# Two-layer network: convolution, windowed attention, pooling mixer and gated FFNs

A Trainium2 kernel in Tile, and a series of changes to it. Each change is traced through the code, then its result is given.

The kernel runs 1088 token columns in three column blocks of 384, 384 and 320 through a convolution-plus-attention mixer, a gated FFN, a pooling mixer and a second gated FFN. Weights arrive one [128, 1024] unit at a time in the order of `UNITS`; `W.take` pops them in code order, and three slots, six once the `wb` pool is added after attention, rotate except those in `W.kept`. Each product with a weight unit is three F32R matmuls on high and low parts, summed in PSUM. PE issues in code order because of `manual_schedule`, while the other engines may be reordered under the tracked dependencies and slot counts. `later` holds closures that the next `flush`, called at the end of every `mm3`, emits, so the place of a norm's matmul on PE depends on which `flush` runs it.

## The inputs

The reference program's inputs, by name, type and shape:

~~~text
x_prompt: float32 [1, 1024, 1024]
x_sample: float32 [8, 8, 1024]
cache_conv: float32 [1, 8, 30, 512]
cache_k: float32 [1, 8, 128, 2, 64]
cache_v: float32 [1, 8, 128, 2, 64]
state_pool: float32 [1, 8, 15, 1024]
norm_mix: float32 [2, 1024]
norm_ffn: float32 [2, 1024]
w_in: float32 [1, 1024, 1792]
q_norm: float32 [1, 64]
k_norm: float32 [1, 64]
sinks: float32 [1, 8]
w_dw: float32 [1, 31, 512]
b_dw: float32 [1, 512]
conv_norm_g: float32 [1, 512]
conv_norm_b: float32 [1, 512]
w_out: float32 [1, 1024, 1024]
w_pool: float32 [1, 4, 256, 256]
pool_scale: float32 [1, 1024]
w_gate: float32 [2, 1024, 2816]
w_up: float32 [2, 1024, 2816]
w_down: float32 [2, 2816, 1024]
~~~

## The kernel

This version passes the check below.

~~~python
from collections import deque
from contextlib import ExitStack
import numpy as np
import concourse.bass as bass
import concourse.tile as tile
from concourse import mybir
from concourse.masks import make_identity
F32 = mybir.dt.float32
F32R = mybir.dt.float32r
BF16 = mybir.dt.bfloat16
AF = mybir.ActivationFunctionType
ALU = mybir.AluOpType
PSUM = bass.MemoryType.PSUM
P = 128
D = 1024
KT = D // P
SEQ = 1024
DEC = 8
NS = DEC * DEC
FF = 2816
FT = FF // P
CW = 31
HALO = CW - 1
CT = 4
HD = 64
NH = 8
WIN = 128
PB = 15
RMS_EPS = 1e-6
LN_EPS = 1e-5
NEG = -1e30
C0 = (0, 384, 768)
CWID = (384, 384, 320)
NC = 3
PC = (384, 384, 256)
HALF = (slice(0, 64), slice(64, 128))
IN_FIRST = ['a0', 'g0', 'k', 'a1', 'g1', 'v', 'q0', 'q1', 'q2', 'q3']
IN_FILL = ['a2', 'g2', 'a3', 'g3']
NB = 2
APART = (0, 3)
HEAD = (0, 2)
TAIL = (2, 0)
PRE = (False, True, True)
SS_PE = (False, True, True)
DELAY = (1, 1, 2)
LATE = (False, False, False)
SQ_EARLY = (True, False, False)
EXTS_LATE = False
NT = 6
LAG = 4000.0
NORM_DVE = 0
CONV_LOW = 3000
POOL_LOW = 300
PRM = {}
def _prm_layout():
    at = 0
    for name, n in (('norm_mix', 2 * KT), ('norm_ffn', 2 * KT), ('pool_scale', KT), ('w_dw', CT * CW), ('b_dw', CT),
                    ('cn_g', CT), ('cn_b', CT), ('qg', 1), ('kg', 1), ('sinks', NH), ('sink_rows', 1), ('rcnt', 4 * 16)):
        PRM[name] = at
        at += n
    return at
NPRM = _prm_layout()
def _plan(layer):
    def mid(f):
        return [(n, layer, j) for j in range(f, f + NB) for n in ('gate', 'up')] + [('down', layer, j) for j in range(f, f + NB)]
    def apart(f, n, early):
        u, before = [], []
        for i in list(range(n)) * NC:
            g = f + i * NB
            gu = [(m, layer, j) for j in range(g, g + NB) for m in ('gate', 'up')]
            if early and i == 0:
                u += before + gu
            else:
                u += gu[:2] + before + gu[2:]
            before = [('down', layer, j) for j in range(g, g + NB)]
        return u + before
    h, t = HEAD[layer], TAIL[layer]
    u = apart(0, h, True) if h else []
    u, before = u[:len(u) - NB], u[len(u) - NB:]
    last = FT - t * NB
    for f in range(h * NB, last, NB):
        m = mid(f)
        u += m[:2] + before + m[2:]
        before = []
    if t:
        u += apart(last, t, False)
    return u
def _units():
    u = [('in', n) for n in IN_FIRST + IN_FILL]
    u += [('out', k) for k in range(KT)]
    first = _plan(0)
    return u + first[:-NB] + [('pool', 0), ('pool', 1)] + first[-NB:] + _plan(1)
UNITS = _units()
def r32(ap):
    return ap.bitcast(F32)
class Paced:
    def __init__(self, engine, rate, fixed):
        self.engine, self.rate, self.fixed, self.t = engine, rate, fixed, 0.0
    def __getattr__(self, name):
        f = getattr(self.engine, name)
        def call(*a, **k):
            if name in ('matmul', 'transpose'):
                src = k.get('rhs', k.get('in_'))
                n = 1
                for d in (src.shape[1:] if name == 'matmul' else [P]):
                    n *= d
                self.t += n / 2.4 * (1 if src.dtype == F32R else 4) + 3
            else:
                n = 1
                for d in (k['out'] if 'out' in k else a[0]).shape[1:]:
                    n *= d
                self.t += n * self.rate + self.fixed
            return f(*a, **k)
        return call
class Weights:
    def __init__(self, nc, w_ap, raw_pool):
        self.nc, self.w, self.raw = nc, w_ap, raw_pool
        self.slots, self.kept = deque(), []
        self.loaded, self.next, self.ahead = deque(), 0, 1
    def add_pool(self, pool, n, name):
        self.slots.extend((pool, f"{name}{i}") for i in range(n))
    def load(self, convert=True):
        nc = self.nc
        if self.next >= len(UNITS):
            return
        slot = self.slots.popleft()
        pool, nm = slot
        raw = self.raw.tile([P, 1024], F32, tag="raw", name="raw")
        hi = pool.tile([P, 1024], F32R, tag=nm + "h", name="whi")
        lo = pool.tile([P, 1024], F32R, tag=nm + "l", name="wlo")
        nc.sync.dma_start(out=raw, in_=self.w[self.next])
        unit = UNITS[self.next]
        scale = 0.5 if unit[0] == 'in' and unit[1][0] == 'a' else 1.0
        if unit[0] != 'pool':
            self.slots.append(slot)
        else:
            self.kept.append(slot)
        self.loaded.append((hi, lo))
        self.next += 1
        def conv():
            self.S.activation(hi, raw, AF.Copy, scale=scale)
            if scale == 1.0:
                self.V.tensor_tensor(lo, raw, r32(hi), ALU.subtract)
            else:
                self.V.scalar_tensor_tensor(lo, raw, scale, r32(hi), ALU.mult, ALU.subtract)
        if not convert:
            return conv
        conv()
    def release(self):
        self.slots.extend(self.kept)
        self.kept = []
    def take(self, n):
        while len(self.loaded) < n + self.ahead and self.next < len(UNITS):
            self.load()
        return [self.loaded.popleft() for _ in range(n)]
class Act:
    def __init__(self, pool, c):
        w = CWID[c]
        self.hi, self.lo = [None, None], [None, None]
        for h in range(2):
            self.hi[h] = pool.tile([P, 4, w], F32R, tag=f"xh{c}{h}", name=f"xh{c}{h}")
            self.lo[h] = pool.tile([P, 4, w], F32R, tag=f"xl{c}{h}", name=f"xl{c}{h}")
    def __call__(self, kt):
        return self.hi[kt // 4][:, kt % 4, :], self.lo[kt // 4][:, kt % 4, :]
def body(tc, I, O):
    with ExitStack() as ctx:
        ctx.enter_context(tc.manual_schedule(engines={mybir.EngineType.PE}))
        _body(ctx, tc, I, O)
def _body(ctx, tc, I, O):
    nc = tc.nc
    V, S, T, G = Paced(nc.vector, 1.04, 65), Paced(nc.scalar, 0.85, 190), Paced(nc.tensor, 0, 0), nc.gpsimd
    cp = ctx.enter_context(tc.tile_pool(name="const", bufs=1))
    xp = ctx.enter_context(tc.tile_pool(name="xp", bufs=1))
    tp = ctx.enter_context(tc.tile_pool(name="tp", bufs=1))
    wraw = ctx.enter_context(tc.tile_pool(name="wraw", bufs=2))
    wa = ctx.enter_context(tc.tile_pool(name="wa", bufs=1))
    ps = ctx.enter_context(tc.tile_pool(name="ps", bufs=7, space=PSUM))
    st = ctx.enter_context(tc.tile_pool(name="st", bufs=1, space=PSUM))
    W = Weights(nc, I['w'], wraw)
    W.V, W.S = V, S
    W.add_pool(wa, 3, "wa")
    prm = cp.tile([P, NPRM], F32, name="prm")
    def pcol(name, i=0, n=1):
        return prm[:, PRM[name] + i:PRM[name] + i + n]
    def tmp():
        return tp.tile([P, 384], F32, tag="t", bufs=NT, name="t")
    def small(n):
        return tp.tile([P, 8], F32, tag="sm", bufs=8, name="sm")[:, :n]
    def bank():
        return ps.tile([P, 512], F32, tag="ps", name="ps")
    def sbank():
        return st.tile([P, 512], F32, tag="st", name="st")
    later, bg = [], deque()
    def flush():
        todo, later[:] = list(later), []
        for f in todo:
            f()
        pump()
    def behind(n, f):
        later.append(f if n == 0 else lambda: behind(n - 1, f))
    def pump(slack=0.0):
        while bg and V.t < T.t + slack:
            bg.popleft()()
        V.t = max(V.t, T.t - LAG)
    def low(n):
        return tc.high_priority(offset=-n)
    def mm3(out, pairs):
        n = len(pairs)
        for i, ((wh, wl), (xh, xl)) in enumerate(pairs):
            T.matmul(out=out, lhsT=wh, rhs=xh, start=i == 0, stop=False)
            T.matmul(out=out, lhsT=wh, rhs=xl, start=False, stop=False)
            T.matmul(out=out, lhsT=wl, rhs=xh, start=False, stop=i == n - 1)
        flush()
    def wcol(u, k):
        cs = slice(k * P, (k + 1) * P)
        return u[0][:, cs], u[1][:, cs]
    def split(dst, src):
        S.activation(dst[0], src, AF.Copy)
        V.tensor_tensor(dst[1], src, r32(dst[0]), ALU.subtract)
    def split_scaled(dst, src, g):
        S.activation(dst[0], src, AF.Identity, scale=g)
        V.scalar_tensor_tensor(dst[1], src, g, r32(dst[0]), ALU.mult, ALU.subtract)
    def rsqrt_of(r, p, w, e, then=None):
        r0 = tp.tile([P, 384], F32, tag="r0", bufs=1, name="r0")[:, :w]
        ev = (RMS_EPS, LN_EPS)[e]
        S.activation(r0, p, AF.Abs_reciprocal_sqrt, scale=-2.0, bias=eps[:, e:e + 1])
        S.activation(r, r0, AF.Square)
        def newton():
            V.scalar_tensor_tensor(r, p, -0.5 * ev, r, ALU.add, ALU.mult)
            V.scalar_tensor_tensor(r, r, 1.5, r0, ALU.add, ALU.mult)
            if then is not None:
                then()
        later.append(newton)
    class Norm:
        def __init__(self, c, tag="ss"):
            self.c, self.w, self.n, self.tag = c, CWID[c], 0, tag
        def feed(self, src):
            if self.n == 0:
                self.sum = tp.tile([P, 384], F32, tag=self.tag, bufs=1, name="ss")[:, :self.w]
                S.activation(self.sum, src, AF.Square)
            else:
                q = tmp()[:, :self.w]
                S.activation(q, src, AF.Square)
                V.tensor_tensor(self.sum, self.sum, q, ALU.add)
            self.n += 1
        def on_pe(self, src):
            b = bank()[:, :self.w]
            for kt in range(KT):
                q = tmp()[:, :self.w]
                S.activation(q, src[:, kt, :], AF.Square)
                T.matmul(out=b, lhsT=ones_d, rhs=q, start=kt == 0, stop=kt == KT - 1)
            self.rs = tp.tile([P, 384], F32, tag=f"rs{self.c}", bufs=1, name="rs")[:, :self.w]
            rsqrt_of(self.rs, b, self.w, 0)
        def finish(self, then=None):
            self.rs = tp.tile([P, 384], F32, tag=f"rs{self.c}", bufs=1, name="rs")[:, :self.w]
            b = sbank()[:, :self.w]
            T.matmul(out=b, lhsT=ones_d, rhs=self.sum, start=True, stop=True)
            rsqrt_of(self.rs, b, self.w, 0, then)
    conv = tc.tile_pool(name="conv", bufs=1, side="right")
    cvp = conv.__enter__()
    acc = [cvp.tile([P, SEQ + NS], F32, tag=f"acc{i}", name=f"acc{i}") for i in range(CT)]
    convx = tc.tile_pool(name="convx", bufs=2, side="right")
    cxp = convx.__enter__()
    X = [Act(xp, c) for c in range(NC)]
    norms = [None] * NC
    Y = [None] * NC
    kv_pool = tc.tile_pool(name="kv", bufs=1)
    kvp = kv_pool.__enter__()
    kz = kvp.tile([P, 2, SEQ + NS], F32, name="kz")
    v_tok = kvp.tile([P, 9, P], F32, name="v_tok")
    x0_pool = tc.tile_pool(name="x0", bufs=1)
    x0p = x0_pool.__enter__()
    ones_d = cp.tile([P, P], F32, name="ones_d")
    V.memset(ones_d, -0.5 / D)
    eps = cp.tile([P, 2], F32, name="eps")
    V.memset(eps[:, 0:1], RMS_EPS)
    V.memset(eps[:, 1:2], LN_EPS)
    ones_h = cp.tile([P, P], F32, name="ones_h")
    V.memset(ones_h, 0.0)
    V.memset(ones_h[0:HD, 0:HD], -0.5 / HD)
    V.memset(ones_h[HD:P, HD:P], -0.5 / HD)
    ident = cp.tile([P, P], F32, name="ident")
    make_identity(nc, ident)
    ones_v = cp.tile([P, P], F32, name="ones_v")
    V.memset(ones_v, -0.5 / 512)
    x0, w0 = [], []
    for c in range(NC):
        x0.append(x0p.tile([P, KT, CWID[c]], F32, tag=f"x0{c}", name=f"x0{c}"))
        for k in range(0, KT, 2):
            nc.sync.dma_start(out=x0[c][:, k:k + 2, :], in_=I[f'x{c}'][:, k:k + 2, :])
            if c == 0 and k == 0:
                G.dma_start(out=prm, in_=I['prm'])
            if c == 0 and k in (0, 4, 6):
                w0.append(W.load(False))
    G.memset(kz[HD:P, 0, :], 0.0)
    G.memset(kz[0:HD, 1, :], 0.0)
    for kt in range(KT):
        if kt in (1, 4):
            w0.pop(0)()
        split_scaled(X[0](kt), x0[0][:, kt, :], pcol('norm_mix', kt))
    def squares(c):
        norms[c] = Norm(c)
        if not SS_PE[c]:
            for kt in range(KT):
                norms[c].feed(x0[c][:, kt, :])
    def measure(c):
        def scale():
            for kt in range(KT):
                V.tensor_tensor(x0[c][:, kt, :], x0[c][:, kt, :], norms[c].rs, ALU.mult)
                split_scaled(X[c](kt), x0[c][:, kt, :], pcol('norm_mix', kt))
        if SS_PE[c]:
            norms[c].on_pe(x0[c])
        else:
            norms[c].finish()
        if PRE[c]:
            later.append(scale)
    def scaled(b, c):
        if PRE[c]:
            return b
        t = tmp()[:, :CWID[c]]
        V.tensor_tensor(t, b, norms[c].rs, ALU.mult)
        return t
    V.tensor_scalar(pcol('qg'), pcol('qg'), HD ** -0.5, None, ALU.mult)
    def conv_taps(ct, e, es, t0, t1, then=None):
        s = acc[ct][:, SEQ:].rearrange("p (b t) -> p b t", b=DEC)
        left[ct] += CW
        def tap(k):
            left[ct] -= 1
            wk = pcol('w_dw', ct * CW + k)
            todo = [(acc[ct][:, t0:t1], e[:, t0 + k:t1 + k])]
            if t1 == SEQ:
                todo.append((s, es[:, :, k:k + DEC]))
            for dst, src in todo:
                if k == 0:
                    V.tensor_scalar(dst, src, wk, pcol('b_dw', ct), ALU.mult, ALU.add)
                else:
                    V.scalar_tensor_tensor(dst, src, wk, dst, ALU.mult, ALU.add)
        for k in range(CW):
            bg.append(lambda k=k: tap(k))
        if then is not None:
            bg.append(then)
    ln_done = [False] * NC
    left = [0] * CT
    def take_y(c):
        if Y[c] is None:
            Y[c] = Act(xp, c)
    def ln_start(c):
        w = CWID[c]
        cs = slice(C0[c], C0[c] + w)
        mb = bank()[:, :w]
        for ct in range(CT):
            T.matmul(out=mb, lhsT=ones_v, rhs=acc[ct][:, cs], start=ct == 0, stop=ct == CT - 1)
        def center():
            sqs = []
            for ct in range(CT):
                V.scalar_tensor_tensor(acc[ct][:, cs], mb, 2.0, acc[ct][:, cs], ALU.mult, ALU.add)
                sq = tmp()[:, :w]
                S.activation(sq, acc[ct][:, cs], AF.Square)
                sqs.append(sq)
            later.append(lambda: var(sqs))
        def var(sqs):
            vb = bank()[:, :w]
            for ct in range(CT):
                T.matmul(out=vb, lhsT=ones_v, rhs=sqs[ct], start=ct == 0, stop=ct == CT - 1)
            r = tp.tile([P, 384], F32, tag="r", bufs=1, name="r")[:, :w]
            rsqrt_of(r, vb, w, 1, lambda: out(r))
        def out(r):
            ts = []
            take_y(c)
            for ct in range(CT):
                t = tmp()[:, :w]
                V.tensor_tensor(t, acc[ct][:, cs], r, ALU.mult)
                S.activation(t, t, AF.Silu, scale=pcol('cn_g', ct), bias=pcol('cn_b', ct))
                ts.append(t)
            for ct in range(CT):
                split(Y[c](4 + ct), ts[ct])
            ln_done[c] = True
        later.append(center)
    def project(u, c):
        b = bank()[:, :CWID[c]]
        mm3(b, [(wcol(u, k), X[c](k)) for k in range(KT)])
        return b
    class Glu:
        def __init__(self, ct):
            self.ct = ct
            while ct > 1 and left[ct - 2]:
                if bg:
                    bg.popleft()()
                else:
                    flush()
            self.e = cxp.tile([P, HALO + SEQ], F32, tag="ext", bufs=2, name="ext")
            self.es = cxp.tile([P, DEC, HALO + DEC], F32, tag="exts", bufs=2, name="exts")
            V.memset(self.e[:, 0:HALO], 0.0)
            G.dma_start(out=self.es[:, :, 0:HALO], in_=I['cconv'][:, ct])
            self.u = W.take(2)
        def a(self, c):
            self.b = project(self.u[0], c)
        def g(self, c):
            b, bg_ = self.b, project(self.u[1], c)
            if self.ct == 0 and c == 0:
                measure(0)
            later.append(lambda: self.out(c, b, bg_))
        def out(self, c, b, bg_):
            e, es, w = self.e, self.es, CWID[c]
            th = tmp()[:, :w]
            S.activation(th, scaled(bg_, c), AF.Tanh, scale=0.5)
            ar = scaled(b, c)
            pump(1300.0)
            V.scalar_tensor_tensor(e[:, HALO + C0[c]:HALO + C0[c] + PC[c]], th[:, :PC[c]], 1.0, ar[:, :PC[c]], ALU.add, ALU.mult)
            if c == 2:
                V.scalar_tensor_tensor(es[:, :, HALO:], th[:, 256:320].rearrange("p (b t) -> p b t", b=DEC), 1.0,
                                       ar[:, 256:320].rearrange("p (b t) -> p b t", b=DEC), ALU.add, ALU.mult)
            if self.ct in APART:
                conv_taps(self.ct, e, es, C0[c], C0[c] + PC[c],
                          (lambda: later.append(lambda: ln_start(c))) if self.ct == 3 else None)
            elif c == 2:
                conv_taps(self.ct, e, es, 0, SEQ)
            if c == 2:
                G.dma_start(out=O['conv_p'][:, self.ct], in_=e[:, SEQ:])
                G.dma_start(out=O['conv_s'][:, self.ct], in_=es[:, :, DEC:])
    def head_norm(b, c, dsts, g):
        w = CWID[c]
        us, sq = scaled(b, c), tmp()[:, :w]
        S.activation(sq, us, AF.Square)
        def fin():
            m = sbank()[:, :w]
            T.matmul(out=m, lhsT=ones_h, rhs=sq, start=True, stop=True)
            r = tp.tile([P, 384], F32, tag="r", bufs=1, name="r")[:, :w]
            def out():
                for rows, dst in dsts:
                    V.scalar_tensor_tensor(dst, us[rows], g[rows], r[rows], ALU.mult, ALU.mult)
            rsqrt_of(r, m, w, 0, out)
        later.append(fin)
    def values(b, c):
        w = CWID[c]
        if PRE[c]:
            vt = tmp()[:, :w]
            S.activation(vt, b, AF.Copy)
        else:
            vt = scaled(b, c)
        if c == 2:
            G.dma_start(out=O['v_p'], in_=vt[:, 128:256])
            G.dma_start(out=O['v_s'], in_=vt[:, 256:320])
        def fin():
            tb = bank()
            nf = PC[c] // P
            for j in range(nf):
                T.transpose(out=tb[:, j * P:(j + 1) * P], in_=vt[:, j * P:(j + 1) * P], identity=ident)
            S.activation(v_tok[:, 3 * c:3 * c + nf, :], tb[:, :nf * P].rearrange("p (j d) -> p j d", d=P), AF.Copy)
            if c == 2:
                tb = bank()
                T.transpose(out=tb[0:NS, 0:P], in_=vt[:, 256:320], identity=ident)
                S.activation(v_tok[0:NS, 8, :], tb[0:NS, 0:P], AF.Copy)
        later.append(fin)
    def heads(name, u, c):
        b = project(u, c)
        w, o = CWID[c], C0[c]
        if name == 'k':
            head_norm(b, c, [(HALF[kv], kz[HALF[kv], kv, o:o + w]) for kv in range(2)], pcol('kg'))
        elif name == 'v':
            values(b, c)
        else:
            head_norm(b, c, [(slice(0, P), q_sb[:, int(name[1]), o:o + w])], pcol('qg'))
    gl = Glu(0)
    u, = W.take(1)
    for c in range(NC):
        gl.a(c)
        if c == 0:
            squares(0)
        if c + 1 < NC and SQ_EARLY[c + 1]:
            squares(c + 1)
        gl.g(c)
        if c + 1 < NC and not SQ_EARLY[c + 1]:
            squares(c + 1)
        if c + 1 < NC and not LATE[c + 1]:
            measure(c + 1)
        if c == 0:
            w0.pop(0)()
        heads('k', u, c)
        if c + 1 < NC and LATE[c + 1]:
            measure(c + 1)
            flush()
    flush()
    x0_pool.__exit__(None, None, None)
    att = tc.tile_pool(name="att", bufs=1)
    ap = att.__enter__()
    q_sb = ap.tile([P, 4, SEQ + NS], F32, name="q_sb")
    bias = ap.tile([P, NH, 2 * P], BF16, name="bias")
    bias_s = ap.tile([P, 4, 192], BF16, name="bias_s")
    for i in range(2):
        bt = ap.tile([P, 4, 256], F32, tag="P", bufs=2, name="P")
        nc.sync.dma_start(out=bt, in_=I['bias'][:, 4 * i:4 * i + 4])
        S.activation(bias[:, 4 * i:4 * i + 4], bt, AF.Copy)
    bt = ap.tile([P, 4, 256], F32, tag="P", bufs=2, name="P")
    nc.sync.dma_start(out=bt[:, :, :192], in_=I['bias_s'])
    S.activation(bias_s, bt[:, :, :192], AF.Copy)
    qbd = ap.tile([P, DEC, 2, 32], F32, name="qbd")
    G.memset(qbd, 0.0)
    for name in IN_FIRST[3:]:
        if name[0] == 'a':
            gl = Glu(int(name[1]))
            for c in range(NC):
                gl.a(c)
                gl.g(c)
        elif name[0] != 'g':
            u, = W.take(1)
            for c in range(NC):
                heads(name, u, c)
    fill = deque()
    for ct in (2, 3):
        gl = []
        def open_glu(ct=ct, gl=gl):
            gl.append(Glu(ct))
        for c in range(NC):
            def fa(c=c, gl=gl, open_glu=open_glu):
                if not gl:
                    open_glu()
                gl[0].a(c)
            fill.append(fa)
            fill.append(lambda c=c, gl=gl: gl[0].g(c))
    def filler():
        if fill:
            fill.popleft()()
        else:
            flush()
    G.dma_start(out=O['k_old'], in_=I['ck_nat'])
    G.dma_start(out=O['v_old'], in_=I['cv_nat'])
    ck = ap.tile([P, DEC, P], F32, tag="P", bufs=2, name="P")
    nc.sync.dma_start(out=ck, in_=I['ck'])
    cv = ap.tile([P, DEC, P], F32, tag="PT", bufs=2, name="PT")
    nc.sync.dma_start(out=cv, in_=I['cv'])
    filler()
    filler()
    k_new = ap.tile([P, P], F32, name="k_new")
    for kv, rows in enumerate(HALF):
        G.dma_start(out=O['k_p'][rows], in_=kz[rows, kv, SEQ - P:SEQ])
        G.dma_start(out=O['k_s'][rows], in_=kz[rows, kv, SEQ:])
        S.activation(k_new[rows, 0:NS], kz[rows, kv, SEQ:], AF.Copy)
        S.activation(k_new[rows, NS:], kz[rows, kv, 0:P - NS], AF.Copy)
    def softmax(pt, m, sink, n, w):
        es_, den = small(4), small(4)
        V.tensor_scalar(m, m, -1.0, None, ALU.mult)
        V.tensor_tensor(es_, m, sink, ALU.add)
        for g in range(n):
            S.activation(pt[:, g, :w], pt[:, g, :w], AF.Exp, bias=m[:, g:g + 1], accum_out=den[:, g:g + 1])
        S.activation(es_, es_, AF.Exp)
        def over():
            V.tensor_tensor(den, den, es_, ALU.add)
            V.reciprocal(den, den)
            for g in range(n):
                if g < NORM_DVE:
                    V.tensor_scalar(pt[:, g, :w], pt[:, g, :w], den[:, g:g + 1], None, ALU.mult)
                else:
                    S.activation(pt[:, g, :w], pt[:, g, :w], AF.Identity, scale=den[:, g:g + 1])
        later.append(over)
    for kv in range(2):
        rows = slice(kv * HD, kv * HD + HD)
        V.tensor_copy(qbd[rows, :, kv, :].rearrange("p b (g t) -> p b g t", g=4),
                      q_sb[rows, :, SEQ:].rearrange("p g (b t) -> p b g t", b=DEC))
    p_s = ap.tile([P, 4, 192], F32, tag="P", bufs=2, name="P")
    m_s = small(4)
    for t in range(4):
        b = bank()
        for bb in range(2):
            T.matmul(out=b[bb * 64:bb * 64 + 64, 0:P], lhsT=qbd[:, 2 * t + bb].rearrange("p v r -> p (v r)"),
                     rhs=ck[:, 2 * t + bb, :], start=True, stop=True)
        T.matmul(out=b[:, P:2 * P], lhsT=qbd[:, 2 * t:2 * t + 2].rearrange("p b v r -> p (b v r)"), rhs=k_new,
                 start=True, stop=True)
        V.tensor_tensor_reduce(out=p_s[:, t, 0:192], in0=b[:, 0:192], in1=bias_s[:, t, :], scale=1.0, scalar=pcol('sink_rows'),
                               op0=ALU.add, op1=ALU.max, accum_out=m_s[:, t:t + 1])
    softmax(p_s, m_s, pcol('sink_rows').broadcast_to([P, 4]), 4, 192)
    filler()
    pts = ap.tile([P, 2, 512], F32, tag="PT", bufs=2, name="PT")
    tb, tb2 = bank(), bank()
    for t in range(4):
        T.transpose(out=tb[:, t * P:(t + 1) * P], in_=p_s[:, t, 0:P], identity=ident)
        T.transpose(out=tb2[0:NS, t * P:(t + 1) * P], in_=p_s[:, t, P:192], identity=ident)
    S.activation(pts[:, 0, :], tb, AF.Copy)
    V.tensor_copy(pts[0:NS, 1, :], tb2[0:NS, :])
    def sample_out():
        av = bank()
        for b in range(DEC):
            T.matmul(out=av[:, b * 64:b * 64 + 64], lhsT=cv[:, b, :], rhs=pts[:, 0, b * 64:b * 64 + 64], start=b == 0,
                     stop=False, skip_group_check=True)
        T.matmul(out=av, lhsT=v_tok[0:NS, 8, :], rhs=pts[0:NS, 1, :], start=False, stop=True, skip_group_check=True)
        for kv in range(2):
            rows = slice(kv * HD, kv * HD + HD)
            src = av[rows, :].rearrange("p (b v g t) -> p v g b t", b=DEC, v=2, g=4)[:, kv]
            dst = q_sb[rows, :, SEQ:].rearrange("p g (b t) -> p g b t", b=DEC)
            for g in range(4):
                S.activation(dst[:, g], src[:, g], AF.Copy)
    steps = [(n, gp) for n in range(8) for gp in range(2)]
    probs, pts_of, avs = {}, {}, {}
    def scores(i):
        n, gp = steps[i]
        nk = P if n == 0 else 2 * P
        pt = probs[i] = ap.tile([P, 4, 256], F32, tag="P", bufs=2, name="P")
        m = small(4)
        for gi in range(2):
            g = 2 * gp + gi
            b = bank().rearrange("p (v k) -> p v k", v=2)
            T.matmul(out=b[:, :, :nk], lhsT=q_sb[:, g, n * P:(n + 1) * P], rhs=kz[:, :, (n + 1) * P - nk:(n + 1) * P],
                     start=True, stop=True)
            for kv in range(2):
                V.tensor_tensor_reduce(out=pt[:, 2 * gi + kv, :nk], in0=b[:, kv, :nk], in1=bias[:, 2 * g + kv, 256 - nk:],
                                       scale=1.0, scalar=pcol('sinks', 2 * g + kv), op0=ALU.add, op1=ALU.max,
                                       accum_out=m[:, 2 * gi + kv:2 * gi + kv + 1])
        softmax(pt, m, pcol('sinks', gp * 4, 4), 4, nk)
    def turn(i):
        n, gp = steps[i]
        pt = probs.pop(i)
        ptt = pts_of[i] = ap.tile([P, 2, 2, 2, P], F32, tag="PT", bufs=2, name="PT")
        for j in range(1 if n == 0 else 2):
            tb = bank()
            for x in range(4):
                T.transpose(out=tb[:, x * P:(x + 1) * P], in_=pt[:, x, j * P:(j + 1) * P], identity=ident)
            S.activation(ptt[:, j], tb.rearrange("p (g v q) -> p v g q", g=2, v=2), AF.Copy)
    def values_out(i):
        n, gp = steps[i]
        nh = 1 if n == 0 else 2
        if gp == 0:
            avs[n] = bank()
        ptt, av = pts_of.pop(i), avs[n]
        for j in range(nh):
            for kv, rows in enumerate(HALF):
                T.matmul(out=av[rows, gp * 256:gp * 256 + 256], lhsT=v_tok[:, n + 1 - nh + j, rows],
                         rhs=ptt[:, j, kv].rearrange("p g q -> p (g q)"), start=j == 0, stop=j == nh - 1,
                         skip_group_check=True)
        if gp == 1:
            S.activation(q_sb[:, :, n * P:(n + 1) * P], av.rearrange("p (g q) -> p g q", g=4), AF.Copy)
    scores(0)
    filler()
    sample_out()
    scores(1)
    def attn_split(c):
        take_y(c)
        src = q_sb[:, :, C0[c]:C0[c] + CWID[c]]
        split((Y[c].hi[0], Y[c].lo[0]), src)
    for i in range(16):
        if i != 15:
            filler()
        if i == 14:
            attn_split(0)
        turn(i)
        if i + 2 < 16:
            scores(i + 2)
        values_out(i)
    while fill:
        filler()
    attn_split(1)
    attn_split(2)
    convx.__exit__(None, None, None)
    att.__exit__(None, None, None)
    kv_pool.__exit__(None, None, None)
    rp = ctx.enter_context(tc.tile_pool(name="res", bufs=1))
    wb = ctx.enter_context(tc.tile_pool(name="wb", bufs=1))
    W.add_pool(wb, 3, "wb")
    W.ahead = 2
    res = []
    for c in range(NC):
        r = rp.tile([P, KT, CWID[c]], F32, name=f"res{c}")
        nc.sync.dma_start(out=r, in_=I[f'x{c}'])
        res.append(r)
    def kblock(units, src, c, after=None):
        for o in range(KT):
            b = bank()[:, :CWID[c]]
            mm3(b, [(wcol(u, o), src(j)) for j, u in enumerate(units)])
            V.tensor_tensor(res[c][:, o, :], b, res[c][:, o, :], ALU.add)
            if after is not None:
                after(c, o)
    def feed(c, o, gname, goff):
        if o == 0:
            norms[c] = Norm(c, "r" if goff else "ss")
            X[c] = Act(xp, c)
        split_scaled(X[c](o), res[c][:, o, :], pcol(gname, goff + o))
        norms[c].feed(res[c][:, o, :])
    ua = W.take(3)
    for c in range(NC):
        kblock(ua, Y[c], c)
    while bg or any(left):
        if bg:
            bg.popleft()()
        else:
            flush()
    W.ahead = 0
    uc = W.take(5)
    W.ahead = 2
    for c in range(NC):
        while not ln_done[c]:
            flush()
        kblock(uc, lambda j, c=c: Y[c](3 + j), c, after=lambda c, o: later.append(lambda: feed(c, o, 'norm_ffn', 0)))
        if c < NC - 1:
            later.append(lambda c=c: later.append(norms[c].finish))
    flush()
    flush()
    conv.__exit__(None, None, None)
    hp = ctx.enter_context(tc.tile_pool(name="h", bufs=1, side="right"))
    def gate_up(ug, uu, h, j, c):
        w = CWID[c]
        bg = bank()[:, :w]
        mm3(bg, [(wcol(ug, k), X[c](k)) for k in range(KT)])
        if not hasattr(norms[c], 'rs'):
            norms[c].finish()
            flush()
        rs = norms[c].rs
        t, t2 = tmp()[:, :w], tmp()[:, :w]
        V.tensor_tensor(t, bg, rs, ALU.mult)
        S.activation(t, t, AF.Silu)
        bu = bank()[:, :w]
        mm3(bu, [(wcol(uu, k), X[c](k)) for k in range(KT)])
        V.tensor_tensor(t2, bu, rs, ALU.mult)
        V.tensor_tensor(t, t, t2, ALU.mult)
        split((h[0][:, j, :w], h[1][:, j, :w]), t)
    def hidden(i):
        return [hp.tile([P, NB, 384], F32R, tag=f"h{n}{i}", name=f"h{n}{i}") for n in 'hl']
    def hsrc(h, c):
        return lambda j: (h[0][:, j, :CWID[c]], h[1][:, j, :CWID[c]])
    def ffn(layer, before, after, done, pending=()):
        def apart(n, final, wait):
            for c in range(NC):
                if not final:
                    before(c)
                    if wait:
                        wait.pop()()
                for b in range(n):
                    h = hidden(len(seen) % 2)
                    seen.append(h)
                    for j in range(NB):
                        gate_up(*W.take(2), h, j, c)
                        if wait:
                            wait.pop()()
                    def finish(h=h, c=c, b=b):
                        last = final and b == n - 1
                        kblock(W.take(NB), hsrc(h, c), c, after=after if last else None)
                        if last:
                            done(c)
                    wait.append(finish)
            return wait
        seen = [None] * layer
        head, tail = HEAD[layer], TAIL[layer]
        if head:
            pending = apart(head, False, pending)
        else:
            for c in range(NC):
                before(c)
        end = FT // NB - tail
        for b in range(head, end):
            hs = [hidden(c) for c in range(NC)]
            last = not tail and b == end - 1
            for j in range(NB):
                ug, uu = W.take(2)
                for c in range(NC):
                    gate_up(ug, uu, hs[c], j, c)
                    if pending and c == 0:
                        pending.pop()()
            ud = W.take(NB)
            for c in range(NC):
                kblock(ud, hsrc(hs[c], c), c, after=after if last else None)
                if last:
                    done(c)
        if tail:
            return apart(tail, True, [])
    hist = [hp.tile([P, 16 + PB + 384], F32, name=f"hist{i}") for i in range(2)]
    for t in hist:
        V.memset(t[:, 0:16], 0.0)
    ext = [t[:, 16:] for t in hist]
    halo = hp.tile([P, KT, PB], F32, name="halo")
    V.memset(halo, 0.0)
    def sums(e, g, n):
        cur, wd = e, 1
        for lev in range(g + 1):
            lo = PB - (2 ** (g + 1) - 2 * wd)
            nx = ptmp()
            if len(e.shape) == 3:
                nx = nx[:, :DEC * (PB + n)].rearrange("p (b t) -> p b t", b=DEC)
                V.tensor_tensor(nx[:, :, lo:], cur[:, :, lo:], cur[:, :, lo - wd:PB + n - wd], ALU.add)
            else:
                V.tensor_tensor(nx[:, lo:PB + n], cur[:, lo:PB + n], cur[:, lo - wd:PB + n - wd], ALU.add)
            cur, wd = nx, 2 * wd
        return cur, 1.0 / wd
    def pool_in(c):
        norms[c].finish()
        flush()
        X[c] = Act(xp, c)
        with low(POOL_LOW):
            r = norms[c].rs
            n = PC[c]
            for kt in range(KT):
                g = kt // 2
                gain = pcol('norm_mix', KT + kt)
                e, d = ext[kt % 2], ptmp()
                V.tensor_copy(e[:, 0:PB], halo[:, kt, :])
                V.scalar_tensor_tensor(e[:, PB:PB + n], res[c][:, kt, :n], gain, r[:, :n], ALU.mult, ALU.mult)
                V.tensor_copy(halo[:, kt, :], e[:, n:n + PB])
                s, inv = ptmp(), 0.5 / 2 ** g
                w = 2 * 2 ** g
                if g == 0:
                    V.tensor_tensor(s[:, PB:PB + n], e[:, PB:PB + n], e[:, PB - 1:PB - 1 + n], ALU.add)
                else:
                    V.tensor_tensor_scan(s[:, 0:PB + n], e[:, 0:PB + n], hist[kt % 2][:, 16 - w:16 - w + PB + n], 0.0,
                                         ALU.add, ALU.subtract)
                V.scalar_tensor_tensor(d[:, 0:n], s[:, PB:PB + n], inv, e[:, PB:PB + n], ALU.mult, ALU.subtract)
                if c == 0:
                    t = small16()
                    V.tensor_tensor(t, s[:, PB:PB + 16], pcol('rcnt', 16 * g, 16), ALU.mult)
                    V.tensor_tensor(d[:, 0:16], t, e[:, PB:PB + 16], ALU.subtract)
                if c == 2:
                    es = ptmp()[:, :DEC * (PB + DEC)].rearrange("p (b t) -> p b t", b=DEC)
                    G.dma_start(out=es[:, :, 0:PB], in_=I['spool'][:, kt])
                    V.scalar_tensor_tensor(es[:, :, PB:], res[c][:, kt, 256:].rearrange("p (b t) -> p b t", b=DEC), gain,
                                           r[:, 256:].rearrange("p (b t) -> p b t", b=DEC), ALU.mult, ALU.mult)
                    s, inv = sums(es, g, DEC)
                    V.scalar_tensor_tensor(d[:, 256:320].rearrange("p (b t) -> p b t", b=DEC), s[:, :, PB:], inv,
                                           es[:, :, PB:], ALU.mult, ALU.subtract)
                    G.dma_start(out=O['pool_s'][:, kt], in_=es[:, :, DEC:])
                split(X[c](kt), d[:, :CWID[c]])
            if c == 2:
                G.dma_start(out=O['pool_p'], in_=halo)
    def small16():
        return hp.tile([P, 16], F32, tag="s16", bufs=2, name="s16")
    def ptmp():
        return hp.tile([P, 400], F32, tag="pt", bufs=4, name="pt")
    up = []
    def pool_mix(c):
        d = X[c]
        for o in range(KT):
            g = o // 2
            b = bank()[:, :CWID[c]]
            mm3(b, [(wcol(up[g // 2], ((g % 2) * 2 + k) * 2 + o % 2), d(2 * g + k)) for k in range(2)])
            V.scalar_tensor_tensor(res[c][:, o, :], b, pcol('pool_scale', o), res[c][:, o, :], ALU.mult, ALU.add)
            feed(c, o, 'norm_ffn', KT)
        if c == NC - 1:
            W.release()
    def feed_sq(c, o):
        if o == 0:
            norms[c] = Norm(c)
        norms[c].feed(res[c][:, o, :])
    def emit_y(c, o):
        if o % 2 == 1:
            nc.sync.dma_start(out=O[f'y{c}'][:, o - 1:o + 1, :], in_=res[c][:, o - 1:o + 1, :])
    pending = ffn(0, lambda c: None, feed_sq, lambda c: behind(DELAY[c], lambda: pool_in(c)))
    up.extend(W.take(2))
    ffn(1, pool_mix, emit_y, lambda c: None, pending)
_OUT = {'conv_p': (P, CT, HALO), 'conv_s': (P, CT, DEC, HALO), 'k_p': (P, P), 'v_p': (P, P), 'k_s': (P, NS), 'v_s': (P, NS),
        'k_old': (DEC, 120, P), 'v_old': (DEC, 120, P), 'pool_p': (P, KT, PB), 'pool_s': (P, KT, DEC, PB),
        'y0': (P, KT, 384), 'y1': (P, KT, 384), 'y2': (P, KT, 320)}
def layout(inp):
    f = np.float32
    A = {}
    x = np.concatenate([inp['x_prompt'][0], inp['x_sample'].reshape(NS, D)], 0)
    xt = x.T.reshape(KT, P, SEQ + NS).transpose(1, 0, 2)
    for c in range(NC):
        A[f'x{c}'] = xt[:, :, C0[c]:C0[c] + CWID[c]]
    def kcols(w):
        return w.reshape(KT, P, P).transpose(1, 0, 2).reshape(P, KT * P)
    w_in = inp['w_in'][0]
    w_out = inp['w_out'][0]
    heads = w_out[512:].reshape(2, 4, HD, D)
    units = []
    for u in UNITS:
        if u[0] == 'in':
            n = u[1]
            if n[0] == 'a':
                w = w_in[:, int(n[1]) * P:int(n[1]) * P + P]
            elif n[0] == 'g':
                w = w_in[:, 512 + int(n[1]) * P:512 + int(n[1]) * P + P]
            elif n[0] == 'q':
                j = int(n[1])
                w = np.concatenate([w_in[:, 1024 + j * HD:1024 + (j + 1) * HD], w_in[:, 1024 + (4 + j) * HD:1024 + (5 + j) * HD]], 1)
            elif n == 'k':
                w = w_in[:, 1536:1664]
            else:
                w = w_in[:, 1664:1792]
            units.append(kcols(w))
        elif u[0] == 'out':
            k = u[1]
            units.append(heads[:, k].reshape(P, D) if k < 4 else w_out[(k - 4) * P:(k - 3) * P])
        elif u[0] in ('gate', 'up'):
            w = inp['w_gate' if u[0] == 'gate' else 'w_up'][u[1]]
            units.append(kcols(w[:, u[2] * P:(u[2] + 1) * P]))
        elif u[0] == 'down':
            units.append(inp['w_down'][u[1]][u[2] * P:(u[2] + 1) * P])
        else:
            w = inp['w_pool'][0][2 * u[1]:2 * u[1] + 2]
            units.append(w.reshape(2, 2, P, 256).transpose(2, 0, 1, 3).reshape(P, 1024))
    A['w'] = np.stack(units)
    def cols(v):
        return v.reshape(-1, P).T
    prm = np.zeros((P, NPRM), f)
    def put(name, a):
        prm[:, PRM[name]:PRM[name] + a.shape[1]] = a
    put('norm_mix', cols(inp['norm_mix']))
    put('norm_ffn', cols(inp['norm_ffn']))
    put('pool_scale', cols(inp['pool_scale']))
    put('w_dw', inp['w_dw'][0].reshape(CW, CT, P).transpose(2, 1, 0).reshape(P, CT * CW))
    put('b_dw', cols(inp['b_dw']))
    put('cn_g', cols(inp['conv_norm_g']))
    put('cn_b', cols(inp['conv_norm_b']))
    put('qg', np.tile(inp['q_norm'][0], 2)[:, None])
    put('kg', np.tile(inp['k_norm'][0], 2)[:, None])
    put('sinks', np.tile(inp['sinks'][0].reshape(2, 4).T.reshape(1, NH), (P, 1)))
    put('sink_rows', np.tile(np.repeat(inp['sinks'][0], DEC), 2)[:, None])
    pos = np.arange(16)
    put('rcnt', np.tile(np.concatenate([1.0 / np.minimum(w, pos + 1) for w in (2, 4, 8, 16)]).astype(f)[None], (P, 1)))
    A['prm'] = prm
    slopes = np.array([2.0 ** -(h + 1) for h in range(NH)])
    i, j = np.arange(P)[:, None], np.arange(2 * P)[None]
    dist = P + i - j
    ok = (dist >= 0) & (dist < WIN)
    by_g = slopes.reshape(2, 4).T.reshape(1, NH, 1)
    A['bias'] = np.where(ok[:, None], -by_g * dist[:, None], NEG).astype(f)
    bs = np.full((4, 2, NH, DEC, 192), NEG, f)
    t = np.arange(DEC)[:, None]
    for tl in range(4):
        for bb in range(2):
            b = 2 * tl + bb
            dist = np.full((DEC, 192), -1.0)
            dist[:, :P] = P + t - np.arange(P)[None]
            dist[:, P + b * DEC:P + (b + 1) * DEC] = t - np.arange(DEC)[None]
            ok = (dist >= 0) & (dist < WIN)
            bs[tl, bb] = np.where(ok[None], -slopes[:, None, None] * dist[None], NEG)
    A['bias_s'] = bs.reshape(4, P, 192).transpose(1, 0, 2)
    A['cconv'] = inp['cache_conv'][0].reshape(DEC, HALO, CT, P).transpose(3, 2, 0, 1)
    ck, cv = inp['cache_k'][0].reshape(DEC, WIN, P), inp['cache_v'][0].reshape(DEC, WIN, P)
    A['ck'] = ck.transpose(2, 0, 1)
    A['cv'] = cv.transpose(1, 0, 2)
    A['ck_nat'] = ck[:, DEC:]
    A['cv_nat'] = cv[:, DEC:]
    A['spool'] = inp['state_pool'][0].reshape(DEC, PB, KT, P).transpose(3, 2, 0, 1)
    return {k: np.ascontiguousarray(v) for k, v in A.items()}
def unlayout(r):
    y = np.concatenate([r['y0'], r['y1'], r['y2']], 2)
    y = y.transpose(2, 1, 0).reshape(SEQ + NS, D)
    c = np.ascontiguousarray
    def kv_s(old, new):
        new = new.T.reshape(DEC, DEC, P)
        return c(np.concatenate([old, new], 1).reshape(1, DEC, WIN, 2, HD))
    return (c(y[:SEQ].reshape(1, SEQ, D)), c(y[SEQ:].reshape(DEC, DEC, D)),
            c(r['conv_p'].transpose(2, 1, 0).reshape(1, 1, HALO, 512)),
            c(r['k_p'].T.reshape(1, 1, WIN, 2, HD)), c(r['v_p'].T.reshape(1, 1, WIN, 2, HD)),
            c(r['pool_p'].transpose(2, 1, 0).reshape(1, 1, PB, D)),
            c(r['conv_s'].transpose(2, 3, 1, 0).reshape(1, DEC, HALO, 512)),
            kv_s(r['k_old'], r['k_s']), kv_s(r['v_old'], r['v_s']),
            c(r['pool_s'].transpose(2, 3, 1, 0).reshape(1, DEC, PB, D)))
def kernel(**inputs):
    import concourse.bacc as bacc
    from concourse.bass_utils import run_bass_kernel_spmd
    arrays = layout({k: np.asarray(v) for k, v in inputs.items()})
    nc = bacc.Bacc("TRN2", target_bir_lowering=False, num_devices=1)
    ins = {k: nc.dram_tensor(k, a.shape, F32, kind="ExternalInput").ap() for k, a in arrays.items()}
    outs = {k: nc.dram_tensor("o_" + k, s, F32, kind="ExternalOutput").ap() for k, s in _OUT.items()}
    with tile.TileContext(nc) as tc:
        body(tc, ins, outs)
    r = run_bass_kernel_spmd(nc, [arrays], core_ids=[0])
    return unlayout({k: r.results[0]["o_" + k] for k in _OUT})
~~~

## The check

Each version is built for the chip and then run in the instruction-level simulator with its race detector on. The run must end, and the outputs must be finite and agree with the reference within bounds. A version can fail by a data race (a PSUM bank conflict among them), a semaphore race, a deadlock, NaN or inf, wrong values, a read of memory that it has not written, or a refusal by the build. The simulator fills memory that was never written with NaN and refuses most reads of bytes that still belong to an earlier tile. Tile gives a tile its slot at its first write; tiles of one tag take their slots in the order in which the code first writes them, while other ready work may be reordered; a deadlock over slots is found when the kernel is built.

## Change 1, to the kernel above

~~~diff
--- before.py
+++ after.py
@@ -38,11 +38,10 @@
 IN_FILL = ['a2', 'g2', 'a3', 'g3']
 NB = 2
 APART = (0, 3)
-HEAD = (0, 2)
-TAIL = (2, 0)
+HEAD = (0, 1)
+TAIL = (1, 0)
 PRE = (False, True, True)
 SS_PE = (False, True, True)
-DELAY = (1, 1, 2)
 LATE = (False, False, False)
 SQ_EARLY = (True, False, False)
 EXTS_LATE = False
@@ -76,12 +75,9 @@
         return u + before
     h, t = HEAD[layer], TAIL[layer]
     u = apart(0, h, True) if h else []
-    u, before = u[:len(u) - NB], u[len(u) - NB:]
     last = FT - t * NB
     for f in range(h * NB, last, NB):
-        m = mid(f)
-        u += m[:2] + before + m[2:]
-        before = []
+        u += mid(f)
     if t:
         u += apart(last, t, False)
     return u
@@ -196,8 +192,6 @@
         for f in todo:
             f()
         pump()
-    def behind(n, f):
-        later.append(f if n == 0 else lambda: behind(n - 1, f))
     def pump(slack=0.0):
         while bg and V.t < T.t + slack:
             bg.popleft()()
@@ -232,11 +226,11 @@
                 then()
         later.append(newton)
     class Norm:
-        def __init__(self, c, tag="ss"):
-            self.c, self.w, self.n, self.tag = c, CWID[c], 0, tag
+        def __init__(self, c):
+            self.c, self.w, self.n = c, CWID[c], 0
         def feed(self, src):
             if self.n == 0:
-                self.sum = tp.tile([P, 384], F32, tag=self.tag, bufs=1, name="ss")[:, :self.w]
+                self.sum = tp.tile([P, 384], F32, tag="ss", bufs=1, name="ss")[:, :self.w]
                 S.activation(self.sum, src, AF.Square)
             else:
                 q = tmp()[:, :self.w]
@@ -670,7 +664,7 @@
                 after(c, o)
     def feed(c, o, gname, goff):
         if o == 0:
-            norms[c] = Norm(c, "r" if goff else "ss")
+            norms[c] = Norm(c)
             X[c] = Act(xp, c)
         split_scaled(X[c](o), res[c][:, o, :], pcol(gname, goff + o))
         norms[c].feed(res[c][:, o, :])
@@ -739,7 +733,7 @@
         seen = [None] * layer
         head, tail = HEAD[layer], TAIL[layer]
         if head:
-            pending = apart(head, False, pending)
+            apart(head, False, pending).pop()()
         else:
             for c in range(NC):
                 before(c)
@@ -751,8 +745,6 @@
                 ug, uu = W.take(2)
                 for c in range(NC):
                     gate_up(ug, uu, hs[c], j, c)
-                    if pending and c == 0:
-                        pending.pop()()
             ud = W.take(NB)
             for c in range(NC):
                 kblock(ud, hsrc(hs[c], c), c, after=after if last else None)
@@ -838,7 +830,7 @@
     def emit_y(c, o):
         if o % 2 == 1:
             nc.sync.dma_start(out=O[f'y{c}'][:, o - 1:o + 1, :], in_=res[c][:, o - 1:o + 1, :])
-    pending = ffn(0, lambda c: None, feed_sq, lambda c: behind(DELAY[c], lambda: pool_in(c)))
+    pending = ffn(0, lambda c: None, feed_sq, lambda c: later.append(lambda: pool_in(c)))
     up.extend(W.take(2))
     ffn(1, pool_mix, emit_y, lambda c: None, pending)
 _OUT = {'conv_p': (P, CT, HALO), 'conv_s': (P, CT, DEC, HALO), 'k_p': (P, P), 'v_p': (P, P), 'k_s': (P, NS), 'v_s': (P, NS),
~~~

The change sets layer 1's `HEAD` and layer 0's `TAIL` block count to one, runs the head's last `finish` at once, drops `DELAY`, and gives every `Norm` sum the `ss` tag. Two things are to be checked: whether the order of `W.take` calls matches `UNITS`, and whether each `Norm.sum` in the one `ss` slot has its `finish` matmul ahead, in PE order, of any matmul needing the next sum.

Layer 0's tail takes four gate/up units for column block 0. For blocks 1 and 2 the earlier `finish` pops after the first `gate_up`, as `gu[:2] + before + gu[2:]` lists. `up.extend(W.take(2))` meets the pool units, the pending `finish` the two downs behind them, and layer 1's head takes downs first, as `u += before + gu` lists. The final `.pop()()` meets the downs that end `return u + before`. The takes match.

`pool_mix(0)` opens `norms[0].sum`, which fills `ss` (`bufs=1`). The pending `finish` calls `feed_sq`, so `norms[2].sum` needs that slot, and `done(c)` queues `pool_in(2)`. In the next `gate_up`, the `flush` ending the gate `mm3` runs `pool_in(2)`, which emits the `norms[2]` matmul. Only afterwards does `if not hasattr(norms[c], 'rs'):` emit the `norms[0]` matmul.

PE keeps code order. The `norms[2]` matmul waits for a sum without a slot; the one slot waits for the `norms[0]` matmul queued behind it. Neither moves, and the build deadlocks.

Verdict: it deadlocks.

Result: the version deadlocked.

~~~text
DeadlockException: Deadlock detected!
Tile ss_10712 (needed by I-10713, InstActivation from kernel.py::109) is waiting for a slot of tag 'ss' (without tag= or offset=, a tile's tag is its name) of pool 'tp' (bufs=1); all of that tag's slots are held by ss_10599.
Tile t_10788 (needed by I-10789, InstActivation from kernel.py::109) is waiting for a slot of tag 't' (without tag= or offset=, a tile's tag is its name) of pool 'tp' (bufs=6); all of that tag's slots are held by t_10722, t_10733, t_10744, t_10755, t_10766, t_10777.
Tile whi_11043 (needed by I-11046, InstActivation from kernel.py::109) is waiting for a slot of tag 'wb1h' of pool 'wb' (bufs=1); all of that tag's slots are held by whi_10699.
[cut]
~~~

## Change 2, to the kernel above

~~~diff
--- before.py
+++ after.py
@@ -42,7 +42,6 @@
 TAIL = (2, 0)
 PRE = (False, True, True)
 SS_PE = (False, True, True)
-DELAY = (1, 1, 2)
 LATE = (False, False, False)
 SQ_EARLY = (True, False, False)
 EXTS_LATE = False
@@ -76,12 +75,9 @@
         return u + before
     h, t = HEAD[layer], TAIL[layer]
     u = apart(0, h, True) if h else []
-    u, before = u[:len(u) - NB], u[len(u) - NB:]
     last = FT - t * NB
     for f in range(h * NB, last, NB):
-        m = mid(f)
-        u += m[:2] + before + m[2:]
-        before = []
+        u += mid(f)
     if t:
         u += apart(last, t, False)
     return u
@@ -196,8 +192,6 @@
         for f in todo:
             f()
         pump()
-    def behind(n, f):
-        later.append(f if n == 0 else lambda: behind(n - 1, f))
     def pump(slack=0.0):
         while bg and V.t < T.t + slack:
             bg.popleft()()
@@ -739,7 +733,7 @@
         seen = [None] * layer
         head, tail = HEAD[layer], TAIL[layer]
         if head:
-            pending = apart(head, False, pending)
+            apart(head, False, pending).pop()()
         else:
             for c in range(NC):
                 before(c)
@@ -751,8 +745,6 @@
                 ug, uu = W.take(2)
                 for c in range(NC):
                     gate_up(ug, uu, hs[c], j, c)
-                    if pending and c == 0:
-                        pending.pop()()
             ud = W.take(NB)
             for c in range(NC):
                 kblock(ud, hsrc(hs[c], c), c, after=after if last else None)
@@ -838,7 +830,7 @@
     def emit_y(c, o):
         if o % 2 == 1:
             nc.sync.dma_start(out=O[f'y{c}'][:, o - 1:o + 1, :], in_=res[c][:, o - 1:o + 1, :])
-    pending = ffn(0, lambda c: None, feed_sq, lambda c: behind(DELAY[c], lambda: pool_in(c)))
+    pending = ffn(0, lambda c: None, feed_sq, lambda c: later.append(lambda: pool_in(c)))
     up.extend(W.take(2))
     ffn(1, pool_mix, emit_y, lambda c: None, pending)
 _OUT = {'conv_p': (P, CT, HALO), 'conv_s': (P, CT, DEC, HALO), 'k_p': (P, P), 'v_p': (P, P), 'k_s': (P, NS), 'v_s': (P, NS),
~~~

The change runs the head's last `finish` before the middle blocks instead of inside them, and queues each `pool_in` for the next `flush` without `DELAY`. Two things are to be checked: whether `_plan` lists the head's last down units where `finish` now takes them, and whether `pool_in(c)` still replaces `X[c]` after its last layer-0 read and before `pool_mix(c)`.

`_plan(1)` builds its head with `apart(0, h, True)`, whose `return u + before` ends on downs 2 and 3 of layer 1; `u += mid(f)` continues from f = 4. In the code, the last head `gate_up` takes gate and up 3, then `.pop()()` takes two units, exactly those downs. With `seen = [None] * layer` the six head blocks use hidden pairs 1, 0, 1, 0, 1, 0, and the last is read before the middle blocks ask for pair 0 again. The first place holds.

For c = 0 and 1, `done(c)` runs after the first `gate_up` of block c + 1, and the next gate `mm3` flushes `pool_in(c)`; all four tail reads of `X[c]` stand earlier. `pool_in(2)` flushes after layer 1's first gate `mm3`, two column blocks ahead of `pool_mix(2)`. Tags `xh`/`xl` have `bufs=1`, so new writes wait for old reads.

That flush puts the `norms[2]` matmul before the `norms[0]` matmul on PE. Their sums sit in `ss` and `r`, so neither waits for the other's slot.

Verdict: it passes the check.

Result: the version passed the check.

## Change 3, on top of change 2

~~~diff
--- before.py
+++ after.py
@@ -226,11 +226,11 @@
                 then()
         later.append(newton)
     class Norm:
-        def __init__(self, c, tag="ss"):
-            self.c, self.w, self.n, self.tag = c, CWID[c], 0, tag
+        def __init__(self, c):
+            self.c, self.w, self.n = c, CWID[c], 0
         def feed(self, src):
             if self.n == 0:
-                self.sum = tp.tile([P, 384], F32, tag=self.tag, bufs=1, name="ss")[:, :self.w]
+                self.sum = tp.tile([P, 384], F32, tag="ss", bufs=1, name="ss")[:, :self.w]
                 S.activation(self.sum, src, AF.Square)
             else:
                 q = tmp()[:, :self.w]
@@ -664,7 +664,7 @@
                 after(c, o)
     def feed(c, o, gname, goff):
         if o == 0:
-            norms[c] = Norm(c, "r" if goff else "ss")
+            norms[c] = Norm(c)
             X[c] = Act(xp, c)
         split_scaled(X[c](o), res[c][:, o, :], pcol(gname, goff + o))
         norms[c].feed(res[c][:, o, :])
~~~

The change removes the `tag` argument of `Norm`, so the sums fed by `pool_mix` use the `ss` tag with `bufs=1` instead of `r`. Two things are to be checked: whether PE order lets `norms[0].sum` be read and released before a matmul needs `norms[2].sum`, and whether `gate_up` finishes each sum from `pool_mix` before the next `pool_mix` needs the slot.

After `up.extend(W.take(2))`, `pool_mix(0)` runs `feed` with `norms[c] = Norm(c)`, and `norms[0].sum` fills the single `ss` slot. Its only releasing read is the matmul in `norms[0].finish`. Next the pending `finish` of column block 2 calls `feed_sq`; `norms[2].sum` asks for the same slot, and `done(c)` appends `pool_in(2)` to `later`.

`gate_up` for column block 0 then emits its gate `mm3`, whose closing `flush` runs `pool_in(2)` and emits the `norms[2]` matmul. The test `if not hasattr(norms[c], 'rs'):` stands after that `mm3`, so the `norms[0]` matmul comes later. PE is under `manual_schedule`, and the Trainium skill (page "TensorE: Matmul & The Clock Gate") states that matmuls start and complete in program order. The first matmul needs a sum that has no slot; that slot is freed only by the second. The circle is closed with one slot and two sums.

At the second place, the first `gate_up` of each block does emit that block's `finish` ahead of the next `pool_mix`, but PE never gets there: the build deadlocks.

Verdict: it deadlocks.

Result: the version deadlocked.

~~~text
DeadlockException: Deadlock detected!
Tile ss_10784 (needed by I-10785, InstActivation from kernel.py::109) is waiting for a slot of tag 'ss' (without tag= or offset=, a tile's tag is its name) of pool 'tp' (bufs=1); all of that tag's slots are held by ss_10671.
Tile t_10860 (needed by I-10861, InstActivation from kernel.py::109) is waiting for a slot of tag 't' (without tag= or offset=, a tile's tag is its name) of pool 'tp' (bufs=6); all of that tag's slots are held by t_10794, t_10805, t_10816, t_10827, t_10838, t_10849.
Tile whi_11115 (needed by I-11118, InstActivation from kernel.py::109) is waiting for a slot of tag 'wb1h' of pool 'wb' (bufs=1); all of that tag's slots are held by whi_10771.
[cut]
~~~

## Change 4, on top of change 2

~~~diff
--- before.py
+++ after.py
@@ -62,30 +62,26 @@
 def _plan(layer):
     def mid(f):
         return [(n, layer, j) for j in range(f, f + NB) for n in ('gate', 'up')] + [('down', layer, j) for j in range(f, f + NB)]
-    def apart(f, n, early):
+    def apart(f, n):
         u, before = [], []
         for i in list(range(n)) * NC:
             g = f + i * NB
             gu = [(m, layer, j) for j in range(g, g + NB) for m in ('gate', 'up')]
-            if early and i == 0:
-                u += before + gu
-            else:
-                u += gu[:2] + before + gu[2:]
+            u += gu[:2] + before + gu[2:]
             before = [('down', layer, j) for j in range(g, g + NB)]
         return u + before
     h, t = HEAD[layer], TAIL[layer]
-    u = apart(0, h, True) if h else []
+    u = apart(0, h) if h else []
     last = FT - t * NB
     for f in range(h * NB, last, NB):
         u += mid(f)
     if t:
-        u += apart(last, t, False)
+        u += apart(last, t)
     return u
 def _units():
     u = [('in', n) for n in IN_FIRST + IN_FILL]
     u += [('out', k) for k in range(KT)]
-    first = _plan(0)
-    return u + first[:-NB] + [('pool', 0), ('pool', 1)] + first[-NB:] + _plan(1)
+    return u + _plan(0) + [('pool', 0), ('pool', 1)] + _plan(1)
 UNITS = _units()
 def r32(ap):
     return ap.bitcast(F32)
@@ -226,11 +222,11 @@
                 then()
         later.append(newton)
     class Norm:
-        def __init__(self, c, tag="ss"):
-            self.c, self.w, self.n, self.tag = c, CWID[c], 0, tag
+        def __init__(self, c):
+            self.c, self.w, self.n = c, CWID[c], 0
         def feed(self, src):
             if self.n == 0:
-                self.sum = tp.tile([P, 384], F32, tag=self.tag, bufs=1, name="ss")[:, :self.w]
+                self.sum = tp.tile([P, 384], F32, tag="ss", bufs=1, name="ss")[:, :self.w]
                 S.activation(self.sum, src, AF.Square)
             else:
                 q = tmp()[:, :self.w]
@@ -664,7 +660,7 @@
                 after(c, o)
     def feed(c, o, gname, goff):
         if o == 0:
-            norms[c] = Norm(c, "r" if goff else "ss")
+            norms[c] = Norm(c)
             X[c] = Act(xp, c)
         split_scaled(X[c](o), res[c][:, o, :], pcol(gname, goff + o))
         norms[c].feed(res[c][:, o, :])
@@ -709,8 +705,9 @@
         return [hp.tile([P, NB, 384], F32R, tag=f"h{n}{i}", name=f"h{n}{i}") for n in 'hl']
     def hsrc(h, c):
         return lambda j: (h[0][:, j, :CWID[c]], h[1][:, j, :CWID[c]])
-    def ffn(layer, before, after, done, pending=()):
-        def apart(n, final, wait):
+    def ffn(layer, before, after, done):
+        def apart(n, final):
+            wait = []
             for c in range(NC):
                 if not final:
                     before(c)
@@ -729,11 +726,11 @@
                         if last:
                             done(c)
                     wait.append(finish)
-            return wait
-        seen = [None] * layer
+            wait.pop()()
+        seen = []
         head, tail = HEAD[layer], TAIL[layer]
         if head:
-            apart(head, False, pending).pop()()
+            apart(head, False)
         else:
             for c in range(NC):
                 before(c)
@@ -751,7 +748,7 @@
                 if last:
                     done(c)
         if tail:
-            return apart(tail, True, [])
+            apart(tail, True)
     hist = [hp.tile([P, 16 + PB + 384], F32, name=f"hist{i}") for i in range(2)]
     for t in hist:
         V.memset(t[:, 0:16], 0.0)
@@ -830,9 +827,10 @@
     def emit_y(c, o):
         if o % 2 == 1:
             nc.sync.dma_start(out=O[f'y{c}'][:, o - 1:o + 1, :], in_=res[c][:, o - 1:o + 1, :])
-    pending = ffn(0, lambda c: None, feed_sq, lambda c: later.append(lambda: pool_in(c)))
+    ffn(0, lambda c: None, feed_sq, lambda c: later.append(lambda: pool_in(c)))
+    flush()
     up.extend(W.take(2))
-    ffn(1, pool_mix, emit_y, lambda c: None, pending)
+    ffn(1, pool_mix, emit_y, lambda c: None)
 _OUT = {'conv_p': (P, CT, HALO), 'conv_s': (P, CT, DEC, HALO), 'k_p': (P, P), 'v_p': (P, P), 'k_s': (P, NS), 'v_s': (P, NS),
         'k_old': (DEC, 120, P), 'v_old': (DEC, 120, P), 'pool_p': (P, KT, PB), 'pool_s': (P, KT, DEC, PB),
         'y0': (P, KT, 384), 'y1': (P, KT, 384), 'y2': (P, KT, 320)}
~~~

The change ends each `apart` with its last `finish`, adds a `flush` between layers, drops the `early` case from `_plan`, and puts all `Norm` sums under `ss`. Two things are to be checked: whether the unit order in `_plan` matches the takes around the `wait.pop()()` that follows `before(c)`, and whether one `ss` slot serves each sum until its `finish`.

`_plan` now lists `gu[:2] + before + gu[2:]` for every block. Layer 0's tail follows it: the pop after `before(c)` is under `if not final:`, so each `finish` but the last runs after the next block's first `gate_up`, and the last meets the downs that end the list. In layer 1, column block 0 also fits. At block 1 the list reads gate 0, up 0, then downs 2 and 3, then gate 1, up 1. The code runs `pool_mix(1)` and pops the waiting `finish` at once, so `W.take(NB)` hands it gate 0 and up 0 as downs. The following `gate_up` receives downs 2 and 3 as gate and up. Block 2 repeats this.

Each swap exchanges two units for two, all [128, 1024], so the counts realign and the build accepts it. `res[0]` and `res[1]` get a wrong down product, and blocks 1 and 2 get a wrong hidden half.

At the second place, the new `flush()` emits the `norms[2]` matmul before `pool_mix(0)` opens a sum, and `gate_up` finishes each sum before the next `pool_mix`; one `ss` slot serves. The y outputs are wrong, while the pool outputs, computed from layer 0's result, are untouched.

Verdict: it gives wrong values.

Result: the version gave wrong values.

~~~text
output 0 (1, 1024, 1024): relative error 6.002e-02 (under 2e-2 is asked for); farthest at (0, 509, 323): 53.85623550415039 for 78.8330078125
output 1 (8, 8, 1024): relative error 2.520e-02 (under 2e-2 is asked for); farthest at (5, 3, 437): 35.14447021484375 for 26.289203643798828
output 2 (1, 1, 30, 512): relative error 4.676e-07 (under 2e-2 is asked for); farthest at (0, 0, 11, 288): 1.6712087392807007 for 1.671210765838623
output 3 (1, 1, 128, 2, 64): relative error 4.365e-07 (under 2e-2 is asked for); farthest at (0, 0, 0, 1, 6): 2.362823724746704 for 2.362821340560913
output 4 (1, 1, 128, 2, 64): relative error 4.338e-07 (under 2e-2 is asked for); farthest at (0, 0, 92, 1, 62): -2.499083995819092 for -2.499086618423462
[cut]
~~~

## Change 5, on top of change 2

~~~diff
--- before.py
+++ after.py
@@ -226,11 +226,11 @@
                 then()
         later.append(newton)
     class Norm:
-        def __init__(self, c, tag="ss"):
-            self.c, self.w, self.n, self.tag = c, CWID[c], 0, tag
+        def __init__(self, c):
+            self.c, self.w, self.n = c, CWID[c], 0
         def feed(self, src):
             if self.n == 0:
-                self.sum = tp.tile([P, 384], F32, tag=self.tag, bufs=1, name="ss")[:, :self.w]
+                self.sum = tp.tile([P, 384], F32, tag="ss", bufs=2, name="ss")[:, :self.w]
                 S.activation(self.sum, src, AF.Square)
             else:
                 q = tmp()[:, :self.w]
@@ -664,7 +664,7 @@
                 after(c, o)
     def feed(c, o, gname, goff):
         if o == 0:
-            norms[c] = Norm(c, "r" if goff else "ss")
+            norms[c] = Norm(c)
             X[c] = Act(xp, c)
         split_scaled(X[c](o), res[c][:, o, :], pcol(gname, goff + o))
         norms[c].feed(res[c][:, o, :])
@@ -811,7 +811,7 @@
     def small16():
         return hp.tile([P, 16], F32, tag="s16", bufs=2, name="s16")
     def ptmp():
-        return hp.tile([P, 400], F32, tag="pt", bufs=4, name="pt")
+        return hp.tile([P, 400], F32, tag="pt", bufs=3, name="pt")
     up = []
     def pool_mix(c):
         d = X[c]
~~~

The change puts every `Norm` sum under the `ss` tag with two buffers and cuts the `pt` tag of `ptmp` from four buffers to three. Two things are to be checked: whether two `ss` slots cover the sums live together around `pool_mix(0)` and the pending `finish`, and whether three `pt` slots cover the tiles live together in `pool_in(2)`, `sums` included.

`norms[1].sum` of layer 0 is read in `pool_in(1)` before the tail ends. `pool_mix(0)` then opens `norms[0].sum` and the pending `finish` opens `norms[2].sum`: two sums, two `ss` slots. The `norms[2]` matmul in `pool_in(2)` and the `norms[0]` matmul behind it both find their data, and both sums are read before `pool_mix(1)`. The first place holds.

In `pool_in(2)` each `kt` takes `d`, `s`, `es` and one `nx` per level of `sums`. `s` dies once `d[:, 0:n]` is written. For `kt` 0 and 1, g is 0, so `d`, `es` and one `nx` are live: three. At `kt` = 2, g is 1, and `for lev in range(g + 1):` makes a second `nx` computed from the first. Four tiles must be live; `bufs=3`.

The second `nx` waits for a slot. The first `nx` is released only by the add that writes the second. `es` and `d` are both needed by the write of `d[:, 256:320]`, whose source is the second `nx`, and `split` reads `d` after that. No holder can leave, so `X[2]` is never completed and the build deadlocks.

Verdict: it deadlocks.

Result: the version deadlocked.

~~~text
DeadlockException: Deadlock detected!
Tile pt_10958 (needed by I-10959, InstTensorTensor from kernel.py::109) is waiting for a slot of tag 'pt' (without tag= or offset=, a tile's tag is its name) of pool 'h' (bufs=3); all of that tag's slots are held by pt_10946, pt_10953, pt_10956.
Tile xh20_11955 (needed by I-11959, InstActivation from kernel.py::109) is waiting for a slot of tag 'xh20' (without tag= or offset=, a tile's tag is its name) of pool 'xp' (bufs=1); all of that tag's slots are held by xh20_10910.
Tile whi_12133 (needed by I-12136, InstActivation from kernel.py::109) is waiting for a slot of tag 'wa1h' of pool 'wa' (bufs=1); all of that tag's slots are held by whi_11878.
[cut]
~~~

## Change 6, on top of change 2

~~~diff
--- before.py
+++ after.py
@@ -84,8 +84,7 @@
 def _units():
     u = [('in', n) for n in IN_FIRST + IN_FILL]
     u += [('out', k) for k in range(KT)]
-    first = _plan(0)
-    return u + first[:-NB] + [('pool', 0), ('pool', 1)] + first[-NB:] + _plan(1)
+    return u + _plan(0) + [('pool', 0), ('pool', 1)] + _plan(1)
 UNITS = _units()
 def r32(ap):
     return ap.bitcast(F32)
~~~

The change lists the two pool units after all of layer 0's units in `_units`, instead of before its last `NB` down units. Two things are to be checked: whether `up.extend(W.take(2))` and the pending `finish` take their units in the new listed order, and whether the slots held in `W.kept` until `W.release` leave enough for the loads in between.

`W.ahead` is 2, so the last tail `gate_up` of layer 0 leaves downs 20 and 21 loaded. `up.extend(W.take(2))` now pops those two downs, and the pending `finish` pops the two pool units as its downs. The weights are exchanged, which is a fault of values; it could show only in a run, and the build stops earlier.

Six slots exist. Loading the pool units puts two into `W.kept` until `W.release()` in `pool_mix(2)`. The downs' slots went back to `W.slots` at their load, since they are not pool units. The `finish` loads gate 0 and up 0 of layer 1 into the remaining two slots. The first `gate_up` of column block 0 then loads gate 1 and up 1 into the slots of the downs.

Those tiles are `up`, which `pool_mix` reads for all three column blocks, so they are released only after `pool_mix(2)`. On PE, `pool_mix(2)` stands behind the second `gate_up` of block 0, whose matmuls need gate 1 and up 1. The loads wait for `pool_mix(2)`, and it waits for the loads: a deadlock at build.

Verdict: it deadlocks.

Result: the version deadlocked.

~~~text
DeadlockException: Deadlock detected!
Tile whi_10866 (needed by I-10869, InstActivation from kernel.py::108) is waiting for a slot of tag 'wb2h' of pool 'wb' (bufs=1); all of that tag's slots are held by whi_10576.
Tile raw_11108 (needed by I-11111, InstDMACopy from kernel.py::126) is waiting for a slot of tag 'raw' (without tag= or offset=, a tile's tag is its name) of pool 'wraw' (bufs=2); all of that tag's slots are held by raw_10865, raw_10871.
Tile whi_10872 (needed by I-10875, InstActivation from kernel.py::108) is waiting for a slot of tag 'wa0h' of pool 'wa' (bufs=1); all of that tag's slots are held by whi_10582.
If the tiles on a line above must be live at the same time, raise bufs= for their tag or give some of them another tag.
  line 943, in kernel: with tile.TileContext(nc) as tc:
~~~
